# A change to a kernel

A Trainium2 kernel in raw Bass. Each change is traced through the code before it is run; then its result is given, and at the end why.

## The inputs

From the reference program:

~~~python
D_MODEL = 2048
BATCH = 1
SEQ = 256
DEPTH = 1
DEC_BATCH = 1
DEC_SEQ = 32
PAST_LEN = 128
CHUNK = 64
HEAD_DIM = 64
H_A = 12
KV_A = 4
H_IDX = 8
D_IDX = 64
TOPK_MAX = 256
H_B = 10
KV_B = 2
WINDOW = 128
B_PREV = WINDOW // CHUNK
H_C = 10
C_PREV = 8
C_REACH = C_PREV * CHUNK
C_MAX_REL = 256
D_MIX = (H_A + H_B + H_C) * HEAD_DIM
D_FF = 5504
N_BUCKETS = 32
T5_MAX_DIST = 1024
EPS = 1e-6
NEG = -1e30
ATTN_SCALE = HEAD_DIM ** -0.5
IDX_SCALE = (H_IDX * D_IDX) ** -0.5
SPLIT_WIDTHS = (H_A * HEAD_DIM, KV_A * HEAD_DIM, KV_A * HEAD_DIM, H_IDX * D_IDX, D_IDX, H_IDX,
                H_B * HEAD_DIM, KV_B * HEAD_DIM, KV_B * HEAD_DIM,
                H_C * HEAD_DIM, H_C * HEAD_DIM, H_C * HEAD_DIM)
D_IN = sum(SPLIT_WIDTHS)
kernel_name = 'hybrid_streaming_encoder_step'
_drawn_inputs = setup_inputs
def setup_inputs(seed: int = 0) -> dict:
    key = jax.random.key(seed)
    ks = jax.random.split(key, 20)
    nrm = lambda k, shape, s: jax.random.normal(k, shape, jnp.float32) * s
    n_b = min(WINDOW, PAST_LEN)
    n_c = min(C_REACH, PAST_LEN)
    return {
        'x_prompt': nrm(ks[0], (BATCH, SEQ, D_MODEL), 1.0),
        'x_sample': nrm(ks[1], (DEC_BATCH, DEC_SEQ, D_MODEL), 1.0),
        'cache_a_k': nrm(ks[2], (DEPTH, DEC_BATCH, PAST_LEN, KV_A, HEAD_DIM), 1.0),
        'cache_a_v': nrm(ks[3], (DEPTH, DEC_BATCH, PAST_LEN, KV_A, HEAD_DIM), 1.0),
        'cache_a_kidx': nrm(ks[4], (DEPTH, DEC_BATCH, PAST_LEN, D_IDX), 1.0),
        'cache_b_k': nrm(ks[5], (DEPTH, DEC_BATCH, n_b, KV_B, HEAD_DIM), 1.0),
        'cache_b_v': nrm(ks[6], (DEPTH, DEC_BATCH, n_b, KV_B, HEAD_DIM), 1.0),
        'cache_c_k': nrm(ks[7], (DEPTH, DEC_BATCH, n_c, H_C, HEAD_DIM), 1.0),
        'cache_c_v': nrm(ks[8], (DEPTH, DEC_BATCH, n_c, H_C, HEAD_DIM), 1.0),
        'w_in': nrm(ks[9], (DEPTH, D_MODEL, D_IN), D_MODEL ** -0.5),
        'w_out': nrm(ks[10], (DEPTH, D_MIX, D_MODEL), D_MIX ** -0.5),
        'qk_norm': 1.0 + nrm(ks[11], (DEPTH, 6, HEAD_DIM), 0.01),
        'sinks': nrm(ks[12], (DEPTH, H_B), 0.5),
        'c_rel_bias': nrm(ks[13], (DEPTH, 2 * C_MAX_REL + 1, H_C), 0.1),
        't5_rel_bias': nrm(ks[14], (N_BUCKETS, H_A + H_B), 0.1),
        'norm_gains': 1.0 + nrm(ks[15], (DEPTH, 3, D_MODEL), 0.01),
        'w_ffn_gate': nrm(ks[16], (DEPTH, 2, D_MODEL, D_FF), D_MODEL ** -0.5),
        'w_ffn_up': nrm(ks[17], (DEPTH, 2, D_MODEL, D_FF), D_MODEL ** -0.5),
        'w_ffn_down': nrm(ks[18], (DEPTH, 2, D_FF, D_MODEL), D_FF ** -0.5),
    }
def setup_inputs(seed=0):
    import zlib
    import numpy as np
    out = dict(_drawn_inputs(seed))
    spreads = {}
    factors = {'qk_norm': 5.254, 'sinks': 8.0, 'c_rel_bias': 7.729, 't5_rel_bias': 4.903}
    for name, (base, spread) in spreads.items():
        noise = np.random.default_rng([zlib.crc32(name.encode()), seed]).standard_normal(out[name].shape)
        drawn = base * np.exp(spread * noise) if base else spread * noise
        out[name] = __import__('jax').numpy.asarray(drawn.astype(out[name].dtype))
    for name, factor in factors.items():
        out[name] = (out[name] * factor).astype(out[name].dtype)
    return out
~~~

## The kernel

This version passes the check below. Parts that the changes do not touch are left out, as marked.

~~~python
from contextlib import ExitStack
import numpy as np
import concourse.bass as bass
from concourse import mybir
ALU = mybir.AluOpType
ACT = mybir.ActivationFunctionType
AX_X = mybir.AxisListType.X
F32 = mybir.dt.float32
F32R = mybir.dt.float32r
P = 128
HD = 64
CHUNK = 64
H_A, KV_A, H_IDX, H_B, KV_B, H_C = 12, 4, 8, 10, 2, 10
# ... lines 14 to 17 left out
ATTN_SCALE = HD ** -0.5
IDX_SCALE = (H_IDX * HD) ** -0.5
# ... lines 20 to 30 left out
def in_columns():
    widths = (H_A, KV_A, KV_A, H_IDX, 1, H_IDX / HD, H_B, KV_B, KV_B, H_C, H_C, H_C)
    starts = [0]
    for w in widths:
        starts.append(starts[-1] + int(w * HD))
# ... lines 36 to 38 left out
    def heads(a, b):
        return np.concatenate([np.arange(a, a + HD), np.arange(b, b + HD)])
    strips = [whole(qi + i * P) for i in range(4)] + [whole(ki)] + [whole(ka + i * P) for i in range(4)] + [whole(kb), whole(vb)]
    for i in range(5):
        strips += [whole(kc + i * P), whole(qc + i * P), heads(qb + i * HD, qb + (5 + i) * HD), whole(vc + i * P)]
    for i in range(3):
        strips += [heads(qa + (s * 6 + i) * HD, qa + (s * 6 + 3 + i) * HD) for s in range(2)]
    return np.concatenate(strips)
def out_rows():
# ... lines 48 to 50 left out
    return np.concatenate([np.arange(h * HD, (h + 1) * HD) for pair in pairs for h in pair])
# ... lines 52 to 81 left out
def encoder_step(nc, x, cak, cav, caki, cbk, cbv, cck, ccv, w_in, w_out, qk_norm, sinks, c_bias, t5_bias,
                 gains, w_gate, w_up, w_down, onehot,
                 yt, pak, pav, paki, pbk, pbv, pck, pcv, sak, sav, saki, sbk, sbv, sck, scv):
    T_P, T_S = pav.shape[2], sav.shape[2]
# ... lines 86 to 88 left out
    NT = T_P + T_S
    DT, FT = D // P, D_FF // P
    assert T_P == 2 * P and T_S == 32 and PAST == P and w_out.shape[1:] == (16, P)
    assert cbv.shape[2] == P and ccv.shape[2] == P
    C_ROW = c_bias.shape[1]
    K_P, K_S = T_P // 4, (PAST + T_S) // 4
# ... lines 95 to 97 left out
    with ctx:
        def sb(name, shape, dt=F32, scope=ctx):
            return scope.enter_context(nc.sbuf_tensor(name, shape, dt))
        def sem(name):
            return ctx.enter_context(nc.semaphore(name))
# ... lines 103 to 106 left out
        w_hi = [sb(f"w_hi{s}", [P, 16, P], F32R) for s in range(2)]
# ... lines 108 to 111 left out
        with ExitStack() as ffn_scope:
            gu_hi = sb("gu_hi", [P, thirds[0], NT], F32R, ffn_scope)
# ... lines 114 to 116 left out
        ident = sb("ident", [P, P])
        mean_d = sb("mean_d", [P, P])
        mean_hd = sb("mean_hd", [P, P])
        mean_hd2 = sb("mean_hd2", [P, 2])
# ... lines 121 to 130 left out
        warm = gu_hi[:, 0:2, :].rearrange("p k n -> p (k n)")[:, 0:512]
        KEYS = T_P + PAST + T_S
        kt_a = sb("kt_a", [P, 2, KEYS])
        kt_b = sb("kt_b", [P, KEYS])
        kt_i = sb("kt_i", [P, KEYS])
# ... lines 136 to 141 stand in the diff
            g_act = sb("g_act", [P, NT], F32, scope)
            g_sig = sb("g_sig", [P, NT], F32, scope)
            u_act = sb("u_act", [P, NT], F32, scope)
            gu = sb("gu", [P, NT], F32, scope)
            y_t = [sb(f"y_t{s}", [P, NT], F32, scope) for s in range(2)]
# ... lines 147 to 157 stand in the diff
        v_c = sb("v_c", [P, 4, P])
        kt_c = sb("kt_c", [P, KEYS])
        vec_t5 = sb("vec_t5", [H_A + H_B, VEC])
        with ExitStack() as scope:
            t5_rows = sb("t5_rows", [T5_BUCKETS, H_A + H_B], F32, scope)
            hot = sb("hot", [T5_BUCKETS, VEC], F32, scope)
        s_buf = [sb(f"s_buf{s}", [P, 2, T_P]) for s in range(2)]
        s_buf += [z_prep[:, 0:2, 0:T_P], z_prep[:, 2:4, 0:T_P]]
        p_t = [sb(f"p_t{r}", [P, 4, P]) for r in range(3)]
        bias_rev = [sb(f"bias_rev{s}", [P, 2, T_P]) for s in range(2)]
        idx_acc = [sb(f"idx_acc{r}", [P, n]) for r, n in enumerate((2 * P, P, PAST + T_S))]
        a_mask = [sb(f"a_mask{r}", [P, n]) for r, n in enumerate((2 * P, P, PAST + T_S))]
# ... lines 170 to 177 left out
        psum = [ctx.enter_context(nc.psum_tensor(f"bank{b}", [P, 512], F32)) for b in range(8)]
        bank_w = psum[0:2]
        bank_s = psum[2:4]
        bank_t = psum[4:6]
        bank_o = psum[6]
        bank_m = psum[7]
# ... lines 184 to 191 left out
        part_used = sem("wo_strip_half_multiplied")
        x_in = [sem(f"x_loaded{c}") for c in range(4)]
        gains_in = sem("gains_loaded")
        small_in = sem("small_inputs_loaded")
        cache_in = sem("key_caches_loaded")
# ... lines 197 to 202 stand in the diff
        first_in = [[sem(f"first_strip{s}_quarter{q}_loaded") for q in range(4)] for s in range(2)]
        first_hi = sem("first_pair_quarter_hi_ready")
        first_lo = sem("first_pair_quarter_lo_ready")
        second_in = [sem("second_pair_strip_loaded0"), sem("second_pair_strip_loaded1")]
        warm_rdy = sem("warm_tile_set")
# ... lines 208 to 217 left out
        m_done = sem("misc_bank_written")
# ... lines 219 to 254 left out
        pe_passed = sem("narrow_product_begins")
        pool_passed = sem("pool_passed_wait")
        dve_link = sem("vector_step")
        block = ctx.enter_context(nc.Block())
        QUARTERS = [slice(4 * q, 4 * q + 4) for q in range(4)]
# ... lines 260 to 269 stand in the diff
        def buf(ph, s):
            return (ph.n0 + s) % 2
        def raw_tile(ph, j, s):
            n = strip_no(ph, j, s)
            return raw_second[s] if isinstance(n, int) and n in (2, 3) else raw[buf(ph, s)]
# ... lines 275 to 280 left out
        def half_tiles(ph, half):
            return (slice(0, 8), slice(8, ph.tiles))[half ^ (ph.name == "wo")]
# ... lines 283 to 311 left out
        misc_no, norm_no, kout_no, vout_no = {}, {}, {}, {}
        at = 1 + 1
        for step in range(5, 15):
            for it in PREP_ITEMS[step]:
                if it[0] in "nvws":
                    misc_no[it] = at
                    at += 1
# ... lines 319 to 324 left out
        PREP_MISC = range(1 + 1, at)
        def misc_bank(m):
            return bank_o if isinstance(m, int) and m in PREP_MISC and m % 2 == 0 else bank_m
        KEY_NORMS = len(norm_no)
        MISC_CB, MISC_CB0 = 2, at
        MISC_A0 = MISC_CB0 + 4 * MISC_CB
        MISC_A1 = MISC_A0 + 2
        MISC_END = MISC_A1 + 2 * 2 + 1
        VOUT_PREP, KOUT_PREP = len(vout_no), len(kout_no)
        def norm_source(name):
            kt, z, g = {"ka0": (kt_a[:, 0, :], z_prep[:, 0, :], 1), "ka1": (kt_a[:, 1, :], z_prep[:, 1, :], 1),
                        "kb": (kt_b[:, :], z_prep[:, 8, :], 3), "kc": (kt_c[:, :], z_k[:, :], 5)}[name]
            return z, g, [(kt[:, 0:T_P], slice(0, T_P), slice(0, P)), (kt[:, T_P + PAST:KEYS], slice(T_P, NT), slice(0, P))]
# ... lines 338 to 346 left out
        RUN0 = 4 * 6
# ... lines 348 to 352 left out
        def run_sums(v):
# ... lines 354 to 357 left out
            return MISC_A0 + 1 + (body - 5) * 2 + p, body, p
# ... lines 359 to 362 left out
        def s_slot(U, u):
            return (U + u) % 4 if isinstance(U, int) and U >= RUN0 else u % 2
        def wo_bank(j, s):
            return (bank_m, bank_s[1])[s] if isinstance(j, int) and j == 1 else None
        def split_no(ph, j, s, half):
            if ph.name == "wo" and isinstance(j, int) and j == 1:
                return strip_no(ph, 1, 0) * 2 + (1 + s + 2 * half)
            return strip_no(ph, j, s) * 2 + (half + 1)
# ... lines 371 to 377 left out
        def _(sp):
            def pieces(ph, j, s):
                half = [slice(0, 8), slice(8, ph.tiles)]
# ... lines 381 to 389 left out
                return [(raw_tile(ph, j, s)[:, k, :], w[bass.ds(row, P), k, :]) for k in half]
# ... lines 391 to 398 left out
            for ph in phases:
                if ph.name in ("up", "down"):
                    first = 1 if ph.n0 == 0 else 0
                    if first:
# ... lines 403 to 408 left out
                        for c in range(2):
                            sp.dma_start(qk_cols[c * HD:(c + 1) * HD, :], qk_norm).then_inc(small_in, 16)
# ... lines 411 to 413 left out
                        sp.dma_start(kt_a[:, :, T_P:T_P + PAST], cak.rearrange("(t p) k -> p t k", p=P)).then_inc(cache_in, 16)
                        for c in range(2):
                            sp.dma_start(kt_i[c * HD:(c + 1) * HD, T_P:T_P + PAST], caki).then_inc(cache_in, 16)
                        sp.dma_start(kt_b[:, T_P:T_P + PAST], cbk).then_inc(cache_in, 16)
                        sp.dma_start(kc_cache[:, :, :], cck.rearrange("(t p) k -> p t k", p=P)).then_inc(cache_in, 16)
                        sp.dma_start(v_a[:, 2, :], cav[0, 0].rearrange("t h d -> t (h d)")).then_inc(vcache_in, 16)
                        sp.dma_start(v_b[:, 2, :], cbv[0, 0].rearrange("t h d -> t (h d)")).then_inc(vcache_in, 16)
# ... lines 421 to 432 left out
                else:
# ... lines 434 to 436 left out
                    for half in range(2):
                        for s in range(2):
                            sp.wait_ge(lo_rdy, split_no(ph, 1, s, half))
                            dst, src = pieces(ph, 2, s)[1 - half]
                            sp.dma_start(dst, src).then_inc((ld_half if half == 0 else ld_wo)[s], 16)
# ... lines 442 to 451 left out
        def _(pe):
            def products(ph, j, s, rhs, ks, n, first_k, last_k, when=None, bank=None):
                for k in ks:
# ... lines 455 to 459 left out
                    pe.matmul(out, w_hi[b][:, k, :], hi, start=(k == first_k), stop=False)
                    pe.matmul(out, w_hi[b][:, k, :], lo, start=False, stop=False)
                    mm = pe.matmul(out, w_lo[b][:, k, :], hi, start=False, stop=(k == last_k))
                return mm
            def strip(ph, j, s, rhs, when=None, part=(0, None)):
# ... lines 465 to 469 left out
                if a < 8:
                    if a == 0:
                        pe.wait_ge(lo_rdy, n * 2 + 1)
                    mm = products(ph, j, s, rhs, range(a, min(b, 8)), n, 0, ph.tiles - 1, when, bank)
                if b > 8:
                    if a <= 8:
                        pe.wait_ge(lo_rdy, n * 2 + 2)
                    mm = products(ph, j, s, rhs, range(max(a, 8), b), n, 0, ph.tiles - 1, when, bank)
                if b == ph.tiles:
                    mm.then_inc(used, 1)
            def h_rhs(k):
                return h_hi[:, k, :], h_lo[:, k, :]
            def gu_rhs(k):
                return gu_hi[:, k, :], gu_lo[:, k, :]
# ... lines 484 to 490 left out
            def x_norm(index):
                pe.wait_ge(acc_rdy, DT * (index + 1))
                misc_begin([0, 1, MISC_END][index])
                pe.matmul(bank_m[:, 0:NT], mean_d[:, :], sumsq[:, :], start=True, stop=True).then_inc(m_done, 1)
            def head_sum(m, q):
                pe.wait_ge(sq_rdy, q + 1)
                misc_begin(m)
                pe.matmul(misc_bank(m)[:, 0:NT], mean_hd[:, :], sq[:, :], start=True, stop=True).then_inc(m_done, 1)
            def set_sums(m, squares_done, keys, pairs):
                pe.wait_ge(set_sq, squares_done)
                misc_begin(m)
                if keys:
                    pe.matmul(misc_bank(m)[:, 0:NT], mean_hd[:, :].bitcast(F32R), key_hi, start=True, stop=False)
                    pe.matmul(misc_bank(m)[:, 0:NT], mean_hd[:, :].bitcast(F32R), key_lo, start=False, stop=True)
# ... lines 505 to 517 stand in the diff
                if not (paired and b == 1) and not (isinstance(U, int) and U < 1):
                    pe.wait_ge(s_add, U)
                if r == 2:
# ... lines 521 to 527 stand in the diff
                pe.wait_ge(p_rdy, U + 1)
                if not (isinstance(U, int) and U < 2):
                    pe.wait_ge(c_done, U - 1)
                m = ROWS[r]
                if r == 2:
                    settled()
                for c in range(2):
                    if r < 2:
                        for kc in range(NKEY[r] // P):
                            o = (c * (NKEY[r] // P) + kc) * P
                            mm = pe.transpose(bank_t[b][:, o:o + P], s_buf[slot][:, c, kc * P:(kc + 1) * P], ident[:, :])
                    else:
                        pe.transpose(bank_t[b][:, c * P:c * P + m], s_buf[slot][0:m, c, 0:P], ident[0:m, 0:m])
                        mm = pe.transpose(bank_t[b][0:T_S, (2 + c) * P:(2 + c) * P + m], s_buf[slot][0:m, c, P:P + T_S],
                                          ident[0:m, 0:m])
                mm.then_inc(t_done, 1)
            def out_v(U, r, pr, v):
                pe.wait_ge(c_done, U + 1)
                if r == 0 and not (isinstance(pr, int) and pr < 1):
                    pe.wait_ge(olo_rdy, pr)
                out = [bank_o[c * HD:(c + 1) * HD, TOK[r]] for c in range(2)]
                cols = [slice(c * HD, (c + 1) * HD) for c in range(2)]
                if r < 2:
                    nk = NKEY[r] // P
                    for kc in range(nk):
                        for c in range(2):
                            mm = pe.matmul(out[c], v[:, kc, cols[c]], p_t[r][:, c * nk + kc, :], start=(kc == 0), stop=(kc == nk - 1))
                else:
# ... lines 556 to 562 stand in the diff
                kt, v = [kt_c, kt_b], [v_c, v_b]
                def sc(u):
                    p, r = divmod(u, 3)
                    if r == 0:
                        pe.wait_ge(qn_rdy, body * 2 + (p + 1))
                        if p == 0:
# ... lines 569 to 575 stand in the diff
                    p, r = divmod(u, 3)
                    if u == 0:
                        pe.wait_ge(m_free, turn + 1)
# ... lines 579 to 585 stand in the diff
                sc(2)
                sc(3)
                tp(0)
                tp(1)
                piece(2)
                sc(4)
                sc(5)
                tp(2)
                tp(3)
                for u in range(3):
# ... lines 596 to 603 stand in the diff
                order = [11, 12, 13, 14, 15, 8, 9, 10, 6, 7, 0, 3, 1, 4, 2, 5]
                def wo(j, s, first, last):
                    ph, ks = phase["wo"], order[first:last]
                    n, bank = strip_no(ph, j, s), wo_bank(j, s)
                    if first == 0:
# ... lines 609 to 620 left out
                    mm = products(ph, j, s, o_rhs, ks, n, order[0], order[-1], when, bank)
                    if last == 16:
                        mm.then_inc(used, 1)
                    return mm
# ... lines 625 to 648 left out
                def sc(g):
                    body, u = 4 + g // 6, g % 6
                    p, r = divmod(u, 3)
                    if r == 0:
                        pe.wait_ge(qn_rdy, body * 2 + (p + 1))
                    if g == 0:
                        pe.wait_ge(qk_rdy, body + (KEY_NORMS + 1))
# ... lines 656 to 662 stand in the diff
                    body, u = 4 + g // 6, g % 6
                    p, r = divmod(u, 3)
                    if g == 0:
                        pe.wait_ge(m_free, MISC_A0 + 1)
                        pe.wait_ge(vc_ld, body * 16 + 16)
                    out_v(RUN0 + g, r, body * 2 + p, (v_c, v_b)[p] if body == 4 else v_a[:, :, p * P:(p + 1) * P])
                for v in range(14):
# ... lines 670 to 676 stand in the diff
                        pv(g)
                    for g in run_scored(v - 1):
                        tp(g)
                    if run_sums(v):
                        m, body, p = run_sums(v)
                        set_sums(m, a_squares(body, p), False, (p,))
# ... lines 683 to 693 left out
                    wo(j, 1, 0, 16)
            def prep_items(step):
                for it in PREP_ITEMS.get(step, []):
                    if it[0] == "n":
                        head_sum(misc_no[it], norm_no[it])
# ... lines 699 to 705 stand in the diff
                        misc_begin(misc_no[it])
                        pe.wait_ge(evac, phase["prep"].n0 + 5)
                        for t, (a, b) in enumerate(((0, P), (P, 2 * P), (2 * P, NT))):
                            mm = pe.transpose(misc_bank(misc_no[it])[0:b - a, t * H_IDX:(t + 1) * H_IDX], zw[:, a:b], ident[HD:HD + H_IDX, HD:HD + H_IDX])
                        mm.then_inc(m_done, 1)
                    elif it[0] == "i":
# ... lines 712 to 716 left out
                        for c in range(2):
                            half = slice(c * HD, (c + 1) * HD)
                            mm = pe.matmul(psum[2 + u % 2 * 2 + c][0:ROWS[r], 0:NKEY[r]],
                                           z_prep[half, 4 + t, TOK[r]], kt_i[half, KEY0[r]:KEY0[r] + NKEY[r]],
                                           start=True, stop=True)
                        mm.then_inc(iq_done, 1)
            def keep_warm(count):
                for _ in range(count):
                    pe.matmul(bank_m[:, :], warm[:, 0:P], warm, start=True, stop=True)
# ... lines 726 to 729 left out
            def first_pair(ph):
                for q in range(4):
                    for s in range(2):
# ... lines 733 to 737 left out
                            if s == 0:
                                pe.wait_ge(hlo_rdy, k + 1)
                        mm = products(ph, 0, s, h_rhs, range(4 * q, 4 * q + 4), s, 0, DT - 1, when, early_bank(s))
                        if q == 3:
                            mm.then_inc(used, 1)
# ... lines 743 to 748 stand in the diff
                return when
            gated = 0
            for ph in phases:
                if ph.name == "up":
                    if ph.n0 == 0:
# ... lines 754 to 786 left out
                elif ph.name == "cb":
# ... lines 788 to 792 left out
                        pe.wait_ge(evac, i * 4 + ph.n0)
                        attention(i - 1, m, lambda j: strip(ph, i * 2 + j // 2, j % 2, h_rhs),
                                  (m + 1, set_squares(i, 2), True, (0, 1)))
                    cb_body(1)
                    with pe.Fori(2, 5) as i:
# ... lines 798 to 813 stand in the diff
                flat = lambda t: t[0, 0].rearrange("t h d -> t (h d)")
                return v_b, cols, flat(pbv), flat(sbv)[P - T_S:P], 1
            t = int(name[2])
            cols = slice(t * P, (t + 1) * P)
            flat = lambda x: x[0, 0].rearrange("t h d -> t (h d)")[:, cols]
            return v_a, cols, flat(pav), flat(sav), 0
        def k_place(name):
            if name == "ki":
                return kt_i[0:HD, :], paki, saki, 0
            if name == "kb":
                return kt_b, pbk, sbk[:, P - T_S:P], P
            t = int(name[2])
            rows = slice(t * P, (t + 1) * P)
            return kt_a[:, t, :], pak[rows, :], sak[rows, :], 0
        @block.scalar
        def _(act):
            act.dma_start(g_cols[:, :], gains).then_inc(gains_in, 16)
            def split(at, halves=(0, 1)):
                if at is None:
                    return
                ph, j, s = at
# ... lines 835 to 850 left out
                for half in halves:
                    k = half_tiles(ph, half)
                    b = buf(ph, s)
                    act.activation(w_hi[b][:, k, :], raw_tile(ph, j, s)[:, k, :], ACT.Copy).then_inc(hi_rdy, 1)
# ... lines 855 to 861 left out
            def x_norm(index):
                m = [0, 1, MISC_END][index]
                act.wait_ge(m_done, m + 1)
# ... lines 865 to 870 left out
            def deviation(m, q):
                act.wait_ge(m_done, m + 1)
                if not (isinstance(q, int) and q == 0):
                    act.wait_ge(rinv_rdy, q)
                act.activation(sd[:, 0:NT], misc_bank(m)[:, 0:NT], ACT.Sqrt, bias=eps[:, :]).then_inc(m_free, 1)
            def set_deviation(m, b, keys, pairs):
                act.wait_ge(m_done, m + 1)
# ... lines 878 to 887 left out
                act.activation(sd[:, 0 if keys else c0:c1], misc_bank(m)[:, 0 if keys else c0:c1], ACT.Sqrt, bias=eps[:, :])
                c0, c1 = NT + 8 + 2 * pairs[0], NT + 8 + 2 * pairs[-1] + 2
                act.activation(sd[0:T_S, c0:c1], misc_bank(m)[0:T_S, c0:c1], ACT.Sqrt, bias=eps[0:T_S, :]).then_inc(m_free, 1)
            def place_v(m, v, cols):
                act.wait_ge(m_done, m + 1)
                act.activation(v[:, 0:2, cols], misc_bank(m)[:, 0:2 * P].rearrange("p (t c) -> p t c", t=2), ACT.Copy)
                act.activation(v[0:T_S, 3, cols], misc_bank(m)[0:T_S, 2 * P:3 * P], ACT.Copy).then_inc(m_free, 1)
            def exps(U, u, sink, sign=1.0):
                b, r = u % 2, u % 3
                m, n, slot = ROWS[r], NKEY[r], s_slot(U, u)
                act.wait_ge(mx_rdy, U + u + 1)
# ... lines 899 to 904 left out
            def copy_t(U, u):
                b, r = u % 2, u % 3
                act.wait_ge(t_done, U + u + 1)
                if not (isinstance(U, int) and U + u < 3):
                    act.wait_ge(pv_done, U + (u - 2))
                pt = bank_t[b][:, :].rearrange("p (t c) -> p t c", t=4)
                if r < 2:
                    k = 4 - 2 * r
                    a = act.activation(p_t[r][:, 0:k, :], pt[:, 0:k, :], ACT.Copy)
                else:
                    act.activation(p_t[r][:, 0:2, 0:T_S], pt[:, 0:2, 0:T_S], ACT.Copy)
                    a = act.activation(p_t[r][0:T_S, 2:4, 0:T_S], pt[0:T_S, 2:4, 0:T_S], ACT.Copy)
                a.then_inc(c_done, 1)
            def out_hi(U, p, tile):
                act.wait_ge(pv_done, U + (3 * p + 3))
                act.activation(o_hi[:, tile, :], bank_o[:, 0:NT], ACT.Copy).then_inc(ohi_rdy, 1)
            def prep_items(step):
                for it in PREP_ITEMS.get(step, []):
                    if it[0] == "n":
                        z, done = {"ka0": (0, 6), "ka1": (1, 7), "kb": (8, 10)}[it[1]]
                        squares(z_prep[:, z, :], phase["prep"].n0 + done)
                        deviation(misc_no[it], norm_no[it])
                    elif it[0] == "v":
                        v, cols, _, _, _ = v_place(it[1])
                        place_v(misc_no[it], v, cols)
                    elif it[0] == "s":
                        set_deviation(misc_no[it], 0, True, (0, 1))
                    elif it[0] == "w":
                        act.wait_ge(m_done, misc_no[it] + 1)
                        act.activation(w_tok[:, 0:2, :], misc_bank(misc_no[it])[:, 0:2 * H_IDX].rearrange("p (t c) -> p t c", t=2), ACT.Copy)
                        act.activation(w_tok[0:T_S, 2, :], misc_bank(misc_no[it])[0:T_S, 2 * H_IDX:3 * H_IDX], ACT.Copy).then_inc(m_free, 1)
                    elif it[0] == "i":
                        u = it[1]
                        r, _ = idx_units[u]
# ... lines 939 to 941 left out
                        m, n = ROWS[r], NKEY[r]
                        for c in range(2):
                            a = act.activation(s_buf[u % 2][0:m, c, 0:n], psum[2 + u % 2 * 2 + c][0:m, 0:n], ACT.Relu)
                        a.then_inc(irelu, 1)
            def attention_pairs(body, turn, splits, tiles, sums):
                U = body * 6
                for j in range(4):
                    if j == 0:
                        act.wait_ge(v_out, body * 32 + VOUT_PREP * 32)
                        if not (isinstance(body, int) and body == 0):
                            act.wait_ge(pv_done, U)
                        place_v(turn, v_c, slice(0, P))
                    else:
                        if j == 3:
                            out_hi(U, 0, tiles[0])
                        copy_t(U, 2 * j - 2)
                        copy_t(U, 2 * j - 1)
                    if j < 3:
                        exps(U, 2 * j, j == 2)
                        exps(U, 2 * j + 1, j > 0)
                    else:
                        set_deviation(*sums)
                    split(splits[j])
                out_hi(U, 1, tiles[1])
            def last_bodies():
                for v in range(14):
                    j, k = divmod(v, 3)
                    if v == 0:
                        act.wait_ge(v_out, 4 * 32 + VOUT_PREP * 32)
                        act.wait_ge(pv_done, RUN0)
                        place_v(MISC_A0, v_c, slice(0, P))
# ... lines 973 to 975 left out
                    if scored:
                        exps(RUN0, scored[0], v < 3 and scored[0] >= 3, 1.0 if v < 3 else -1.0)
                    if j >= 1 and k < 2:
                        out_hi((j + 3) * 6, k, run_tile(j + 3, k))
                    for g in run_scored(v - 1):
                        copy_t(RUN0, g)
                    if scored:
                        exps(RUN0, scored[1], v < 3 and scored[1] >= 3, 1.0 if v < 3 else -1.0)
# ... lines 984 to 993 left out
            def first_quarter(q):
                k = QUARTERS[q]
                for s in range(2):
                    act.wait_ge(first_in[s][q], 16)
                    ins = act.activation(w_hi[s][:, k, :], raw[s][:, k, :], ACT.Copy)
# ... lines 999 to 1004 left out
                        for t in range(k.start, k.stop):
                            h_upper(0, t)
            def x_squares(half):
                k = slice(8 * half, 8 * half + 8)
                act.activation(x_sq[:, k, :], xT[:, k, :], ACT.Square).then_inc(x_sq_rdy, 1)
# ... lines 1010 to 1015 stand in the diff
                if ph.name == "up":
                    F0 = sum(p.more["size"] for p in phases[:phases.index(ph)] if p.name == "up")
                    def body(j, ph=ph, F0=F0):
                        F = j + F0
                        n = strip_no(ph, j, 0)
# ... lines 1021 to 1040 left out
                        act.activation(gu_hi[:, j, :], gu[:, :], ACT.Copy).then_inc(guh_rdy, 1)
# ... lines 1042 to 1102 left out
        def _(dve):
# ... lines 1104 to 1108 left out
            def split(at, halves=(0, 1)):
                if at is None:
                    return
                ph, j, s = at
                n = strip_no(ph, j, s)
                for half in halves:
                    k = half_tiles(ph, half)
                    dve.wait_ge(hi_rdy, split_no(ph, j, s, half))
                    b = buf(ph, s)
                    dve.tensor_tensor(w_lo[b][:, k, :], raw_tile(ph, j, s)[:, k, :], w_hi[b][:, k, :].bitcast(F32), ALU.subtract)\
# ... lines 1119 to 1134 left out
            def read(n, b, dst, rows=slice(0, P), cols=slice(0, NT)):
                dve.wait_ge(used, n + 1)
                return dve.tensor_tensor(dst, (early_bank(n) or bank_w[b])[rows, cols], rstd[rows, cols], ALU.mult)
            def finish(name, m, q):
# ... lines 1139 to 1144 left out
                for dst, cols, rows in places:
                    ins = dve.scalar_tensor_tensor(dst, z[rows, cols], qk_cols[rows, gain:gain + 1], rinv[rows, cols], ALU.mult, ALU.mult)
                ins.then_inc(qk_rdy, 1)
            def set_inverses(m, b, keys, pairs):
# ... lines 1149 to 1152 left out
                dve.reciprocal(q_scale[0:T_S, c0:c1], sd[0:T_S, NT + c0:NT + c1]).then_inc(scale_rdy, 1)
                if keys:
# ... lines 1155 to 1160 left out
                    for dst, cols, rows in places:
                        ins = dve.scalar_tensor_tensor(dst, z[rows, cols], qk_cols[rows, gain:gain + 1], rinv[rows, cols], ALU.mult, ALU.mult)
                    ins.then_inc(qk_rdy, 1)
            def smax(kind, body, u):
                U = body * 6
                b, r, p = u % 2, u % 3, u // 3
                slot = s_slot(U, u)
                m, n = ROWS[r], NKEY[r]
                dve.wait_ge(qk_done, U + (u // 2 * 2 + 2))
                if not (isinstance(U, int) and U + u < 2):
                    dve.wait_ge(t_done, U + (u - (3 if isinstance(U, int) and U + u >= RUN0 + 2 else 1)))
# ... lines 1172 to 1176 left out
                rev = [slice(None, None, -1), slice(P - 1, None, -1), slice(T_P - 1, T_P - 1 - n, -1)][r]
# ... lines 1178 to 1180 left out
                for c in range(2):
                    x = scale_col(p, r) + c
                    ins = dve.scalar_tensor_tensor(s_buf[slot][0:m, c, 0:n], bank_s[c][0:m, b * T_P:b * T_P + n], q_scale[0:m, x:x + 1],
                                                   bias_rev[p][0:m, c, rev], ALU.mult, ALU.add)
                ins.then_inc(s_add, 1)
                dve.wait_ge(s_add, U + (u + 1))
# ... lines 1187 to 1204 left out
            def inverse(kind, body, u):
                b, r, p = u % 2, u % 3, u // 3
                slot = s_slot(body * 6, u)
                m = ROWS[r]
# ... lines 1209 to 1214 left out
                n = NKEY[r]
# ... lines 1216 to 1221 left out
            def attention_pairs(body, splits, reads, tiles, sums, late):
                for j in range(4):
# ... lines 1224 to 1229 left out
                    else:
                        out_lo(body, 0, tiles[0])
                        reads[j]()
                        set_inverses(*sums)
# ... lines 1234 to 1237 left out
            def last_bodies():
# ... lines 1239 to 1241 left out
                def part(x, half):
                    split(run_strip(x), (half,))
# ... lines 1244 to 1248 left out
                for v in range(12):
                    j, k = divmod(v, 3)
                    g0, g1 = run_scored(v)
                    if k == 0 and j:
                        scales(MISC_A0 + 2 * j - 1, 0, j + 4)
                    smax(*unit(g0))
                    if k == 1 and j:
                        scales(MISC_A0 + 2 * j, 1, j + 4)
# ... lines 1257 to 1279 left out
            def prep_items(step):
                for it in PREP_ITEMS.get(step, []):
                    if it[0] == "n":
                        finish(it[1], misc_no[it], norm_no[it])
                    elif it[0] == "s":
                        set_inverses(misc_no[it], 0, True, (0, 1))
                    elif it[0] == "i":
                        u = it[1]
                        r, t = idx_units[u]
                        m, n = ROWS[r], NKEY[r]
                        dve.wait_ge(irelu, u + 1)
                        if u == 0:
                            dve.wait_ge(m_free, misc_no[("w",)] + 1)
# ... lines 1293 to 1303 left out
            def top_keys(r, first, last):
                m, n, rounds = ROWS[r], NKEY[r], (K_P if r < 2 else K_S) // 8
# ... lines 1306 to 1311 left out
                for _ in range(first, last):
# ... lines 1313 to 1316 left out
            dve.memset(warm.bitcast(F32), 1.0).then_inc(warm_rdy, 1)
            for tile, value in ((mean_d[:, :], 1.0 / D), (eps[:, :], EPS), (mean_hd[:, :], 0.0),
                                (mean_hd[0:HD, 0:HD], 1.0 / HD), (mean_hd2[:, :], 0.0), (mean_hd2[0:HD, 0:1], 1.0 / HD),
                                (mean_hd2[HD:P, 1:2], 1.0 / HD)):
                link(dve.memset(tile, value))
            dve.wait_ge(consts, 1)
            dve.memset(mean_hd[HD:P, HD:P], 1.0 / HD).then_inc(consts, 1)
            def first_quarter(q):
                k = QUARTERS[q]
                for s in range(2):
# ... lines 1327 to 1330 left out
                    ins = dve.tensor_tensor(w_lo[s][:, k, :], raw[s][:, k, :], w_hi[s][:, k, :].bitcast(F32), ALU.subtract)
# ... lines 1332 to 1354 left out
            for ph in phases:
                if ph.name == "up":
                    F0 = sum(p.more["size"] for p in phases[:phases.index(ph)] if p.name == "up")
                    def body(j, ph=ph, F0=F0):
# ... lines 1359 to 1392 left out
                        dve.tensor_tensor(gu_lo[:, j, :], gu[:, :], gu_hi[:, j, :].bitcast(F32), ALU.subtract).then_inc(gul_rdy, 1)
                    bodies(dve, ph, body, peel_first=3 if ph.n0 == 0 else ph.more["first"])
                elif ph.name in ("down", "wo"):
# ... lines 1396 to 1400 left out
                    if h_after:
                        dve.wait_ge(m_done, [0, 1, 2][index])
# ... lines 1403 to 1439 left out
                elif ph.name == "prep":
                    def body(j, ph=ph):
# ... lines 1442 to 1445 left out
                        read(n, buf(ph, 0), z_prep[:, 4 + j * 2, :]).then_inc(evac, 1)
                        split(following(ph, j, 1))
                        read(n + 1, buf(ph, 1), z_prep[:, 4 + j * 2 + 1, :]).then_inc(evac, 1)
# ... lines 1449 to 1453 left out
                    read(n, b, zw, rows=slice(HD, HD + H_IDX))
                    for copy in range(2):
                        for cols, first in ((slice(0, T_P), 0), (slice(T_P, NT), T_P + PAST)):
                            dst = kt_i[copy * HD:(copy + 1) * HD, first:first + cols.stop - cols.start]
                            ins = read(n, b, dst, rows=slice(0, HD), cols=cols)
                    ins.then_inc(evac, 1)
                    dve.wait_ge(evac, n + 1)
                    for t in range(5, ph.strips):
                        split(following(ph, t // 2, t % 2))
                        dst = z_prep[:, t - 5 if t < 9 else t - 1, :]
# ... lines 1464 to 1466 left out
                elif ph.name == "cb":
                    zs = [z_k, z_q[0], z_q[1], z_v]
# ... lines 1469 to 1473 left out
                    def body(i, ph=ph):
                        n = i * 4 + ph.n0
                        m = i * MISC_CB + (MISC_CB0 - MISC_CB)
                        def whole(t):
# ... lines 1478 to 1481 left out
                            else:
                                dve.wait_ge(m_done, m + 1)
# ... lines 1484 to 1493 left out
                    last_bodies()
        @block.gpsimd
        def _(pool):
            pool.memset(ident[:, :], 0.0).then_inc(pool_built, 1)
            pool.wait_ge(pool_built, 1)
# ... lines 1499 to 1504 stand in the diff
            for src, dst in ((cbv, sbv), (ccv, scv)):
                pool.dma_start(dst[0, 0, 0:P - T_S], src[0, 0, T_S:P]).then_inc(misc_out, 16)
            for src, dst in ((cbk, sbk), (cck, sck)):
                pool.dma_start(dst[:, 0:P - T_S], src[:, T_S:P]).then_inc(misc_out, 16)
            pool.wait_ge(cache_in, 16 * 5)
# ... lines 1510 to 1513 left out
            def windows(first, step, count, apart):
                return bass.AP(vec_dram.tensor, first * VEC, [[step * VEC, count], [1, P], [apart * VEC, 2], [1, T_P]])
            c_win = bass.AP(c_bias.tensor, C_ROW - VEC, [[2 * C_ROW, 5], [1, P], [C_ROW, 2], [1, T_P]])
            win = {"c": c_win, "b": windows(H_A, 1, 5, 5),
                   "a0": windows(0, 1, 3, 3), "a1": windows(6, 1, 3, 3)}
            def load_bias(kind, at, p, body):
# ... lines 1520 to 1522 left out
                pool.dma_start(bias_rev[p][:, :, :], win[kind][at]).then_inc(bias_ld[p], 16)
                if kind in "bc":
                    pool.wait_ge(bias_ld[p], body * 16 + 16)
                    settled()
                    if kind == "b":
                        pool.memset(bias_rev[p][CHUNK:P, :, T_P - CHUNK:T_P], NEG).then_inc(window_msk, 1)
# ... lines 1529 to 1533 left out
            def place_c_cache(i):
                pool.tensor_copy(kt_c[:, T_P:T_P + PAST], kc_cache[:, i, :]).then_inc(kc_rdy, 1)
                pool.wait_ge(kc_rdy, i + 1)
                settled()
                pool.dma_start(v_c[:, 2, :], ccv_t[:, bass.ds(i * P, P)]).then_inc(vc_ld, 16)
            ccv_t = ccv[0, 0].rearrange("t h d -> t (h d)")
            def place_q(b, p, n_done, number, gain):
# ... lines 1541 to 1545 left out
                pool.tensor_scalar(q_n[p][:, :], z[:, :], qk_cols[:, gain:gain + 1], ATTN_SCALE, ALU.mult, ALU.mult).then_inc(qn_rdy, 1)
                pool.wait_ge(qn_rdy, b * 2 + (p + 1))
                settled()
            def key_squares(b, n_done):
                pool.wait_ge(evac, n_done)
                settled()
                pool.tensor_tensor(sq_set[0], z_k[:, :], z_k[:, :], ALU.mult).then_inc(key_sq, 1)
                pool.wait_ge(key_sq, b * 2 + 1)
                settled()
                pool.tensor_copy(key_hi, sq_set[0]).then_inc(key_sq, 1)
                pool.wait_ge(key_sq, b * 2 + 2)
                settled()
                pool.tensor_tensor(key_lo, sq_set[0], key_hi.bitcast(F32), ALU.subtract).then_inc(set_sq, 1)
                pool.wait_ge(set_sq, set_squares(b, 0))
                settled()
            def square(z, which, n_done, number):
                pool.wait_ge(evac, n_done)
                settled()
                pool.tensor_tensor(sq_set[which], z[:, :], z[:, :], ALU.mult).then_inc(set_sq, 1)
                pool.wait_ge(set_sq, number)
                settled()
            def store_v(m, v, cols, prompt, sample, first):
                pool.wait_ge(m_free, m + 1)
                settled()
                pool.dma_start(prompt.rearrange("(t p) c -> p t c", p=P), v[:, first:2, cols]).then_inc(v_out, 16)
                pool.dma_start(sample, v[0:T_S, 3, cols]).then_inc(v_out, 16)
            def store_k(kt, prompt, sample, first):
                pool.dma_start(prompt, kt[:, first:T_P]).then_inc(k_out, 16)
                pool.dma_start(sample, kt[:, T_P + PAST:KEYS]).then_inc(k_out, 16)
            flat = lambda x: x[0, 0].rearrange("t h d -> t (h d)")
            def store_c(m, i):
                cols = bass.ds(i * P, P)
                store_v(m, v_c, slice(0, P), flat(pcv)[:, cols], flat(scv)[P - T_S:P, cols], 0)
                pool.wait_ge(qk_rdy, i + (KEY_NORMS + 1))
                settled()
                store_k(kt_c, pck[cols, :], sck[cols, P - T_S:P], 0)
# ... lines 1582 to 1588 left out
            for step in range(5, 15):
# ... lines 1590 to 1595 left out
                for it in PREP_ITEMS[step]:
                    if it[0] == "v":
                        store_v(misc_no[it], *v_place(it[1]))
# ... lines 1599 to 1605 left out
            def attend(body, nxt, at, turn, project):
                U, b = body * 6, body + 1
                if project == "cb":
                    key_squares(b, b * 4 + (cb.n0 + 1))
                if turn is not None:
                    store_c(turn, body)
                if nxt:
                    load_bias(nxt[0], at, 0, b)
# ... lines 1614 to 1618 left out
                if nxt and nxt[0] == "c":
                    pool.wait_ge(pv_done, U + 3)
                    settled()
                    place_c_cache(at)
                if nxt:
                    load_bias(nxt[1], at, 1, b)
# ... lines 1625 to 1629 left out
            attend(4, ("a0", "a1"), 0, MISC_A0, "a")
# ... lines 1631 to 1637 left out
def kernel(**inputs):
# ... lines 1639 to 1658 left out
    seq, dec, width = shape["x_prompt"][1], shape["x_sample"][1], shape["x_prompt"][2]
    rows = np.concatenate([laid["x_prompt"][0], laid["x_sample"][0]])
    add_input("x", rows.T.reshape(width // P, P, seq + dec).transpose(1, 0, 2))
# ... lines 1662 to 1665 left out
    outs = [(seq, KV_A, HD), (seq, KV_A, HD), (seq, 1, HD), (window, KV_B, HD), (window, KV_B, HD), (seq, H_C, HD), (seq, H_C, HD),
            (dec, KV_A, HD), (dec, KV_A, HD), (dec, 1, HD), shape["cache_b_k"][2:], shape["cache_b_v"][2:],
            shape["cache_c_k"][2:], shape["cache_c_v"][2:]]
    keys = (0, 2, 3, 5, 7, 9, 10, 12)
    args.append(nc.dram_tensor("out_y", (width, seq + dec), F32, kind="ExternalOutput").ap())
# ... lines 1671 to 1681 left out
~~~

## The check

Each version is built for the chip and then run in the instruction-level simulator with its race detector on. The run must end, and the outputs must be finite and agree with the reference within bounds. A version can fail by a data race, a semaphore race, a deadlock, NaN or inf, wrong values, a read of memory that it has not written, or a refusal by the build. The simulator fills memory that was never written with NaN and refuses most reads of bytes that still belong to an earlier tile. The race detector takes semaphore waits and drains, with what follows from them, as order. Queue order serves between TensorE's matmuls and transposes, except in the row-tile case below; on another engine it does not order a compute instruction's write after an earlier compute instruction's read, whatever the distance. It also counts as data races, when nothing orders them, two engines on one PSUM bank and 32-partition quadrant, reads included; two matmuls from different row tiles of one tiling mode into one bank and quadrant; and two Pool instructions in which different Q7 cores both read or both write the same 16 partitions, the cores being counted from each operand's start partition. A wait on an engine's compute instruction covers its earlier compute instructions. Most reads of SBUF or PSUM bytes last written under another tensor's name are refused, padding included.

## Change 1, to the kernel above

~~~diff
--- before.py
+++ after.py
@@ -136,6 +136,9 @@
         kc_cache = sb("kc_cache", [P, 5, P])
         v_a = sb("v_a", [P, 4, 2 * P])
         v_b = sb("v_b", [P, 4, P])
+        WIDE = T_P + P
+        z_v_wide = sb("z_v", [P, WIDE])
+        q_wide = [sb(f"q_n{s}", [P, WIDE]) for s in range(2)]
         with ExitStack() as scope:
             x_sq = sb("x_sq", [P, DT, NT], F32, scope)
         with ExitStack() as scope:
@@ -147,11 +150,13 @@
         z_prep = sb("z_prep", [P, 10, NT])
         z_q = [sb(f"z_q{s}", [P, NT]) for s in range(2)]
         z_k = sb("z_k", [P, NT])
-        z_v = sb("z_v", [P, NT])
+        z_v = z_v_wide[:, 0:NT]
         zw = z_v[HD:HD + H_IDX, :]
-        q_n = [sb(f"q_n{s}", [P, NT]) for s in range(2)]
+        q_n = [q[:, 0:NT] for q in q_wide]
         sq = sb("sq", [P, NT])
-        sq_set = [z_prep[:, 4 + i, :] for i in range(3)]
+        sq_room = z_prep[:, 4:8, :].rearrange("p k n -> p (k n)")
+        sq_wide = [sq_room[:, at:at + WIDE] for at in (0, NT, NT + WIDE)]
+        sq_set = [t[:, 0:NT] for t in sq_wide]
         key_hi, key_lo = o_hi[:, 5, :], o_lo[:, 5, :]
         sd = sb("sd", [P, NT + 12])
         rinv = sb("rinv", [P, NT])
@@ -197,6 +202,7 @@
         vcache_in = sem("v_cache_loaded")
         pool_built = sem("pool_constants_cleared")
         consts = sem("constants_built")
+        pads_rdy = sem("unused_rows_and_columns_cleared")
         t5_done = sem("t5_vectors_multiplied")
         t5_rdy = sem("t5_vectors_copied")
         vec_out = sem("bias_vectors_stored")
@@ -260,10 +266,12 @@
         def early_bank(n):
             return psum[2 + n] if isinstance(n, int) and n < 4 else None
         TOK = [slice(P, 2 * P), slice(0, P), slice(T_P, NT)]
+        FULL = [slice(P, 2 * P), slice(0, P), slice(T_P, WIDE)]
         ROWS = [P, P, T_S]
         NKEY = [T_P, P, PAST + T_S]
         KEY0 = [0, 0, T_P]
         CONSTS = 2
+        PADS = 7
         IN_STRIP = {"prep": 0, "cb": 11, "a": 31}
         def strip_no(ph, j, s):
             return j * 2 + (ph.n0 + s)
@@ -505,13 +513,13 @@
                 for p in pairs:
                     for r in range(3):
                         c = NT + scale_col(p, r)
-                        mm = pe.matmul(misc_bank(m)[0:ROWS[r], c:c + 2], sq_set[1 + p][:, TOK[r]], mean_hd2[:, :], start=True, stop=True)
+                        mm = pe.matmul(misc_bank(m)[:, c:c + 2], sq_wide[1 + p][:, FULL[r]], mean_hd2[:, :], start=True, stop=True)
                 mm.then_inc(m_done, 1)
-            def turn_rows(m, tile, sample0):
+            def turn_rows(m, tile, width=T_S):
                 misc_begin(m)
                 for t in range(2):
                     pe.transpose(misc_bank(m)[:, t * P:(t + 1) * P], tile[:, t * P:(t + 1) * P], ident[:, :])
-                pe.transpose(misc_bank(m)[0:T_S, 2 * P:3 * P], tile[:, sample0:sample0 + T_S], ident[:, :]).then_inc(m_done, 1)
+                pe.transpose(misc_bank(m)[0:width, 2 * P:3 * P], tile[:, T_P:T_P + width], ident[:, :]).then_inc(m_done, 1)
             def settled():
                 pe.sem_inc(pe_passed, 1)
             def scores(U, r, b, q, kt, paired):
@@ -521,7 +529,7 @@
                     settled()
                 for c in range(2):
                     half = slice(c * HD, (c + 1) * HD)
-                    mm = pe.matmul(bank_s[c][0:ROWS[r], b * T_P:b * T_P + NKEY[r]], q[half, TOK[r]],
+                    mm = pe.matmul(bank_s[c][:, b * T_P:b * T_P + NKEY[r]], q[half, FULL[r]],
                                    kt[half, KEY0[r]:KEY0[r] + NKEY[r]], start=True, stop=True)
                 mm.then_inc(qk_done, 1)
             def turn_p(U, r, b, slot):
@@ -556,7 +564,7 @@
                     for c in range(2):
                         pe.matmul(out[c], v[:, 2, cols[c]], p_t[r][:, c, 0:T_S], start=True, stop=False)
                     for c in range(2):
-                        mm = pe.matmul(out[c], v[0:T_S, 3, cols[c]], p_t[r][0:T_S, 2 + c, 0:T_S], start=False, stop=True)
+                        mm = pe.matmul(out[c], v[:, 3, cols[c]], p_t[r][:, 2 + c, 0:T_S], start=False, stop=True)
                 mm.then_inc(pv_done, 1)
             def attention(body, turn, piece, sums):
                 U, pr = body * 6, body * 2
@@ -569,7 +577,7 @@
                             pe.wait_ge(qk_rdy, body + (KEY_NORMS + 1))
                     if u == 2:
                         pe.wait_ge(kc_rdy, body + 1)
-                    scores(U + u, r, u % 2, q_n[p], kt[p], True)
+                    scores(U + u, r, u % 2, q_wide[p], kt[p], True)
                 def tp(u):
                     turn_p(U + u, u % 3, u % 2, u % 2)
                 def pv(u):
@@ -579,7 +587,7 @@
                         pe.wait_ge(vc_ld, body * 16 + 16)
                     out_v(U + u, r, pr + p, v[p])
                 piece(0)
-                turn_rows(turn, z_v, T_P)
+                turn_rows(turn, z_v_wide, P)
                 sc(0)
                 sc(1)
                 piece(1)
@@ -596,8 +604,8 @@
                     pv(u)
                 piece(3)
                 tp(4)
+                set_sums(*sums)
                 tp(5)
-                set_sums(*sums)
                 for u in range(3, 6):
                     pv(u)
             def last_bodies():
@@ -656,7 +664,7 @@
                     if g == 2:
                         pe.wait_ge(kc_rdy, body + 1)
                     kt = (kt_c, kt_b)[p] if body == 4 else kt_a[:, p, :]
-                    scores(RUN0 + g, r, g % 2, q_n[p], kt, True)
+                    scores(RUN0 + g, r, g % 2, q_wide[p], kt, True)
                 def tp(g):
                     turn_p(RUN0 + g, g % 3, g % 2, s_slot(RUN0, g))
                 def pv(g):
@@ -670,7 +678,7 @@
                     piece(v)
                     if v == 0:
                         pe.wait_ge(evac, phase["a"].n0)
-                        turn_rows(MISC_A0, z_v, T_P)
+                        turn_rows(MISC_A0, z_v_wide, P)
                     for g in run_scored(v):
                         sc(g)
                     for g in run_outputs(v):
@@ -699,7 +707,7 @@
                     elif it[0] == "v":
                         tile, strips = {"va0": (2, 8), "va1": (3, 9), "vb": (9, 11)}[it[1]]
                         pe.wait_ge(evac, phase["prep"].n0 + strips)
-                        turn_rows(misc_no[it], z_prep[:, tile, :], T_P)
+                        turn_rows(misc_no[it], z_prep[:, tile, :])
                     elif it[0] == "s":
                         set_sums(misc_no[it], set_squares(0, 2), True, (0, 1))
                     elif it[0] == "w":
@@ -743,6 +751,7 @@
             pe.wait_ge(warm_rdy, 1)
             keep_warm(13)
             pe.wait_ge(consts, CONSTS)
+            pe.wait_ge(pads_rdy, PADS)
             def h_when(index):
                 def when(k):
                     pe.wait_ge(hlo_rdy, DT * index + k + 1)
@@ -798,16 +807,6 @@
                         cb_body(i)
                 elif ph.name == "a":
                     last_bodies()
-            for _ in range(5):
-                for c in range(2):
-                    half = slice(c * HD, (c + 1) * HD)
-                    pe.matmul(psum[2 + c][:, 0:NT], w_hi[0][half, 0, :], gu_hi[half, 0, :], start=True, stop=True)
-            for _ in range(4):
-                pe.matmul(psum[4][:, :], w_hi[0][:, 0, :], warm, start=True, stop=True)
-            for _ in range(5):
-                pe.matmul(psum[5][:, 0:2 * P], w_hi[0][:, 0, :], warm[:, 0:2 * P], start=True, stop=True)
-            for _ in range(5):
-                pe.matmul(psum[6][0:3 * P // 4, 0:NT], w_hi[0][:, 0, 0:3 * P // 4], gu_hi[:, 0, :], start=True, stop=True)
         def v_place(name):
             if name == "vb":
                 cols = slice(0, P)
@@ -1010,6 +1009,7 @@
             act.wait_ge(warm_rdy, 1)
             act.activation(table_first[:, :], warm[:, 0:3].bitcast(F32), ACT.Copy)
             act.wait_ge(gains_in, 16)
+            act.wait_ge(pads_rdy, PADS)
             for q in range(4):
                 first_quarter(q)
             for ph in phases:
@@ -1499,6 +1499,9 @@
             pool.affine_select(out=ident[:, :], in_=ident[:, :], compare_op=ALU.not_equal, fill=1.0, base=0,
                                pattern=[[-1, P]], channel_multiplier=1).then_inc(consts, 1)
             pool.wait_ge(consts, 1)
+            for pad in (z_v_wide[:, NT:WIDE], q_wide[0][:, NT:WIDE], q_wide[1][:, NT:WIDE], p_t[2][:, 2:4, 0:T_S],
+                        v_a[:, 3, :], v_b[:, 3, :], v_c[:, 3, :]):
+                pool.memset(pad, 0.0).then_inc(pads_rdy, 1)
             def settled():
                 pool.sem_inc(pool_passed, 1)
             pool.wait_ge(hlo_rdy, DT)
~~~

### Trace

1. The hunks in order.
- New tensors `z_v_wide`, `q_wide[0..1]`, each [128, WIDE = 384], allocated before the `x_sq` scope.
- `z_v` and `q_n` become views `[:, 0:288]`. `sq_set` moves inside `z_prep[:, 4:8, :]` at offsets 0, 288 and 672.
- New semaphore `pads_rdy`.
- `FULL` (third entry 256:384) and `PADS = 7`.
- `set_sums` writes 128 partitions from `sq_wide`; `turn_rows` takes a width.
- `scores` writes 128 partitions of `bank_s[c]`.
- The last PV matmul contracts over 128 rows of `v[:, 3]` and `p_t[2][:, 2 + c]`.
- `attention` uses `q_wide` and `turn_rows(turn, z_v_wide, P)`.
- `set_sums(*sums)` moves before `tp(5)`.
- `last_bodies` uses `q_wide` and `z_v_wide`; the prep `turn_rows` keeps width 32.
- PE waits on `pads_rdy`; the trailing dummy matmuls go.
- ACT waits on `pads_rdy`.
- Pool gains seven memsets.

2. The count. The pad tuple holds `z_v_wide`, two `q_wide`, `p_t[2]`, `v_a`, `v_b` and `v_c`, seven entries. Each does `.then_inc(pads_rdy, 1)`, which gives 7 = `PADS`. The memsets follow `pool.wait_ge(consts, 1)`, which Pool's own `affine_select` can satisfy, and they precede `pool.wait_ge(hlo_rdy, DT)`. PE and ACT therefore wait on nothing that depends on them, and no cycle forms.

3. Do the memsets collide with each other? All start at partition 0 and cover 128 partitions, so core k writes partitions 16k..16k+15 in every one. The Pool rule needs different cores on the same 16 partitions, which does not arise. The targets are also seven different tensors.

4. Space. `z_v` and two `q_n` grow by 96 × 4 = 384 bytes each, 1,152 bytes per partition. They also now sit below the scoped tensors instead of possibly sharing their bytes. The total cannot be formed from the printed lines.

5. Whose bytes do the early memsets write? `z_v_wide`, `q_wide`, `v_a` and `v_b` are allocated on `ctx` before the scopes of `x_sq` and `g_act`...`y_t`, so they own their bytes. The diff moved `z_v` and `q_n` there. `v_c` and `p_t` stay below those scopes. A scope frees its bytes on exit, so tensors declared after it can reuse them.
- `x_sq` is [128, 16, 288] fp32, 18,432 bytes from a base B. The `g_act` scope holds 6 × 1,152 = 6,912 bytes from B.
- After the change, from B: `z_prep` 11,520; `z_q` 2,304 (13,824); `z_k` 1,152 (14,976); `sq` 1,152 (16,128); `sd` 1,200 (17,328); `rinv` 1,152 (18,480).
- `v_c` comes after `rinv`, so it starts at B + 18,480 or later, past the end of `x_sq` at B + 18,432. Alignment padding only moves it further.
The margin is 48 bytes, and `v_c[:, 3, :]` lies a further 1,536 bytes in. `p_t[2]` is far beyond both scopes.
The `t5_rows`/`hot` scope is followed by `s_buf` (2 × 2,048) and then `p_t[0]`, `p_t[1]` (2,048 each). `p_t[2][:, 2:4]` starts 9,216 bytes after that scope's base. `VEC` is left out; `hot` would need about 2,280 columns to reach it, while the `windows` pattern spans only 128 + 256 elements of a row. `gu_hi` of `ffn_scope` is larger, and most of lines 108 to 130, which decide what overlays it, are left out.

6. `sq_wide`. `sq_room` has 4 × 288 = 1,152 columns. The views are 0:384, 288:672 and 672:1056, all in bounds.
- `sq_set[0]` = 0:288 is plane 4 and `sq_set[1]` = 288:576 is plane 5, both as before.
- `sq_set[2]` = 672:960 now spans planes 6 and 7; before it was 576:864.
- The pad of `sq_wide[1]` is 576:672 (plane 6, columns 0:96). The pad of `sq_wide[2]` is 960:1056 (plane 7, columns 96:192).
Neither pad overlaps an `sq_set`. Who wrote them? `read(n, buf(ph, 0), z_prep[:, 4 + j * 2, :])` and its partner fill planes 4 to 7 for j = 0, 1, over all 128 partitions and 288 columns, under the name `z_prep`. PE waits on a later `evac` value (`phase["prep"].n0 + strips`, from strip 8) before any set sum, which covers those writes. The values are finite and land in partitions 32..127, which `set_deviation` does not read (`[0:T_S, c0:c1]`).

7. Does Pool's `square` into plane 7 overtake a reader? The indexer matmul reads `z_prep[half, 4 + t, TOK[r]]`, with t up to 3, and `square` now writes plane 7, columns 0:96. Plane 6 was already overwritten by the old `sq_set[2]`, and planes 4 and 5 by the others. The printed wait in `square` is `pool.wait_ge(evac, n_done)`. If that count belongs to a strip that PE multiplied after the last indexer unit, plane 7 is covered by it. The order in `PREP_ITEMS` and Pool's lines 1582 to 1605 are left out, so the printed lines neither show a fault nor close it.

8. Wider PSUM writes. The r = 2 sums now touch quadrants 1 to 3 of the misc bank, in the same `misc_begin(m)` turn in which r = 0, 1 already write all four. `turn_rows` likewise writes 128 partitions for t = 0, 1 under the same turn. Columns 256:384 fit in 512.
In `scores`, r = 2 now writes all quadrants of `bank_s[c]`. `smax` waits for `qk_done` ≥ U + (u // 2 × 2 + 2), the whole pair, and the pair's first unit waits `s_add` ≥ U. The pairs are (r0, r1), (r2, r0), (r1, r2). Each holds a full-height unit, so both banks are held whole between those two waits. The two row tiles c = 0, 1 still go to different banks. The q pad is zero, so rows 32..127 are 0.

9. The PV matmul. Rows 32..127 of `v[:, 3]` and `p_t[2][:, 2:4, 0:32]` are zero from the memsets, and later writers touch only `[0:T_S]`. The product adds 0 × 0. Those later writers are ACT's `place_v` and `copy_t`, ordered by `act.wait_ge(pads_rdy, PADS)`; PE's reads are ordered by its own wait. The DMAs write `v_*[:, 2, :]`, which is disjoint. `store_v` reads `v[0:T_S, 3]` after `m_free`, which follows ACT. The matmul now uses the same 128-row tile as its `start=True` partner in `bank_o`.

10. The swap. `set_sums` needs `set_sq` from Pool and `m_free` from `place_v` at j = 0, and `tp(5)` now waits behind it. ACT's j = 3 runs `copy_t(U, 4)`, `copy_t(U, 5)`, then `set_deviation`, so the sums merely finish earlier. Pool's squares need `evac` of the strips in `piece(0)` to `piece(2)`. On DVE, `reads[j]()` at j = 3 follows `out_lo`, which needs `pv(2)`, already issued. Nothing printed on that chain waits on `t_done` for unit 5. Pool's printed `pv_done` wait is U + 3, met before `piece(3)`. `set_sums` writes `bank_m`, while `tp(5)` writes `bank_t[1]`.

11. The removed block had no waits and no increments, and nothing reads its results.

12. Weighing. No printed line shows a certain fault. The open points are plane 7 against the indexer reads (a race), an overlay of `v_c` or `p_t[2]` with `ffn_scope` bytes, and space; all rest on omitted lines. The riskiest new access is the 128-row read of `v[:, 3]` and `p_t[2][:, 2 + c]`, closed by `pe.wait_ge(pads_rdy, PADS)` after the memsets. The forecast is a pass.

Verdict before the run: it passes the check (chance of passing: 62 in 100).

### Result

The version passed the check. It also gave the right result on a Trainium2 chip.

## Why change 1 passed

A near version read memory that it had not written, or went out of bounds:

~~~text
RuntimeError: Attempt to read data for sbuf tensor q_n0 (id: 54) accessed memory that's potentially conflicting with
  - x_sq (line 100, 
~~~

From that version to this one:

~~~diff
--- before.py
+++ after.py
@@ -137,4 +137,7 @@
         v_a = sb("v_a", [P, 4, 2 * P])
         v_b = sb("v_b", [P, 4, P])
+        WIDE = T_P + P
+        z_v_wide = sb("z_v", [P, WIDE])
+        q_wide = [sb(f"q_n{s}", [P, WIDE]) for s in range(2)]
         with ExitStack() as scope:
             x_sq = sb("x_sq", [P, DT, NT], F32, scope)
@@ -148,9 +151,6 @@
         z_q = [sb(f"z_q{s}", [P, NT]) for s in range(2)]
         z_k = sb("z_k", [P, NT])
-        WIDE = T_P + P
-        z_v_wide = sb("z_v", [P, WIDE])
         z_v = z_v_wide[:, 0:NT]
         zw = z_v[HD:HD + H_IDX, :]
-        q_wide = [sb(f"q_n{s}", [P, WIDE]) for s in range(2)]
         q_n = [q[:, 0:NT] for q in q_wide]
         sq = sb("sq", [P, NT])
~~~

The riskiest place is the padding, columns 288:384 of `q_wide` and `z_v_wide`. Pool zeroes it once, early. Much later `scores` reads the pad of `q_wide` as `q[half, FULL[r]]`, and `turn_rows` reads that of `z_v_wide` as `tile[:, T_P:T_P + width]`. The check's rule decides: most reads of bytes last written under another tensor's name are refused, padding included.

It holds because `z_v_wide = sb("z_v", [P, WIDE])` and `q_wide = [sb(f"q_n{s}", [P, WIDE]) ...]` stand before the scope of `x_sq`, so they share no bytes with it.

The near version allocated them after `z_k`, in bytes freed by that scope. `z_prep`, `z_q` and `z_k` take 14,976 bytes from the base of `x_sq`, alignment aside. `z_v` ends at 16,512 and `q_n0` at 18,048, with its pad at 17,664 to 18,048, inside the 18,432 bytes of `x_sq`. `x_squares` likely wrote there after the memset, and no printed line rewrites the pad. The message names `q_n0` and `x_sq` but not the reader, likely the r = 2 matmul in `scores`. The pad of `z_v`, at 16,128 to 16,512, lay inside `x_sq` too, and `turn_rows` reads it earlier in `attention`; the printed lines do not show why the message names `q_n0`. The original kernel had `q_n` there too, but read only columns that `place_q` rewrites.

On a chip the stale squares would likely feed only rows 32..127 of `bank_s` and, through the pad of `z_v`, of the misc bank's columns 256:384, which the printed lines of `smax` and `place_v` do not read (not run).

The trace in hindsight. Step 5 decided it: the widened tensors "own their bytes" because they precede the `x_sq` scope, the placement the near version lacked. Its sums recount: 18,432, 6,912, 18,480, margin 48, 9,216. Steps 4, 5 (`ffn_scope`, `VEC`), 7 and 10 rested on left-out lines, as did step 6's claim that PE's `evac` wait precedes every set sum. The pass settles, for the simulator's rules, the space, the overlay of `v_c` and `p_t[2]`, and plane 7 against the indexer reads. Step 12 ranked the 128-row PV read as riskiest; the near run points at the `q_wide` pad instead.

To carry over. When a change widens an operand into padding that is zeroed once at the start, check that the tensor is allocated outside bytes freed by a scoped tensor that is written after the memset. Add up the offsets of every padded tensor against the end of that scope.
